# A change to a kernel

A Trainium2 kernel in raw Bass. Each change is traced through the code before it is run; then its result is given, and at the end why.

## The inputs

From the reference program:

~~~python
D_MODEL = 1024
BATCH = 1
SEQ = 512
DEPTH = 2
MEM_LEN = 256
D_FF = ((8 * D_MODEL // 3 + 255) // 256) * 256
D_MIX = D_MODEL
W_A = 3 * D_MIX // 8
W_B = 3 * D_MIX // 8
W_C = D_MIX - W_A - W_B
RG_BLOCK = 64
RG_HEADS = W_A // RG_BLOCK
RG_CONV_K = 4
RG_C = 8.0
GLA_HEADS = 4
GLA_DV = W_B // GLA_HEADS
GLA_DK = GLA_DV // 2
GLA_RANK = 16
GLA_TAU = 16.0
GLA_CHUNK = 64
CONV_K = 31
CONV_GROUPS = 4
XA_HEADS = 4
XA_HEAD_DIM = D_MODEL // XA_HEADS
ALPHA = (2.0 * DEPTH) ** 0.25
BETA = (8.0 * DEPTH) ** -0.25
EPS = 1e-5
SPLIT_SIZES = (W_A, W_A, GLA_HEADS * GLA_DK, GLA_HEADS * GLA_DK, W_B, W_B, GLA_RANK, 2 * W_C)
N_IN_COLS = 2 * W_A + 2 * GLA_HEADS * GLA_DK + 2 * W_B + GLA_RANK + 2 * W_C
kernel_name = "hybrid_rglru_gla_conformer_deepnorm"
~~~

The reference program's inputs, by name, type and shape:

~~~text
x: float32 [1, 512, 1024]
mem: float32 [1, 256, 1024]
ffn1_w_in: float32 [2, 1024, 5632]
ffn1_w_out: float32 [2, 2816, 1024]
ln1_g: float32 [2, 1024]
ln1_b: float32 [2, 1024]
mix_w_in: float32 [2, 1024, 2448]
rg_conv_w: float32 [2, 4, 384]
rg_conv_b: float32 [2, 384]
rg_w_r: float32 [2, 6, 64, 64]
rg_b_r: float32 [2, 384]
rg_w_i: float32 [2, 6, 64, 64]
rg_b_i: float32 [2, 384]
rg_lambda: float32 [2, 384]
gla_w_gate: float32 [2, 16, 192]
gla_b_gate: float32 [2, 192]
gla_norm_g: float32 [2, 96]
cv_dw_w: float32 [2, 31, 256]
cv_dw_b: float32 [2, 256]
cv_gn_g: float32 [2, 256]
cv_gn_b: float32 [2, 256]
mix_w_out: float32 [2, 1024, 1024]
ln2_g: float32 [2, 1024]
ln2_b: float32 [2, 1024]
xa_w_q: float32 [2, 1024, 1024]
xa_w_kv: float32 [2, 1024, 2048]
xa_w_o: float32 [2, 1024, 1024]
ln3_g: float32 [2, 1024]
ln3_b: float32 [2, 1024]
ffn2_w_in: float32 [2, 1024, 5632]
ffn2_w_out: float32 [2, 2816, 1024]
ln4_g: float32 [2, 1024]
ln4_b: float32 [2, 1024]
~~~

## The kernel

This version passes the check below. Parts that the changes do not touch are left out, as marked.

~~~python
import concourse.bass as bass
from concourse import mybir
from contextlib import ExitStack
F32 = mybir.dt.float32
F32R = mybir.dt.float32r
U32 = mybir.dt.uint32
ALU = mybir.AluOpType
ACT = mybir.ActivationFunctionType
AX = mybir.AxisListType
LAYERS = 2
SEQ = 512
D = 1024
MEM = 256
D_FF = 2816
P = 128
KT = D // P
FT = D_FF // P
TT = SEQ // P
ALPHA = (2.0 * LAYERS) ** 0.25
EPS = 1e-5
W_A, W_B, W_C = 384, 384, 256
AT, CT = W_A // P, W_C // P
RG_K, CONV_K = 4, 31
HEADS, DK, DV, RANK, CHUNK = 4, 48, 96, 16, 64
# ... lines 25 to 33 left out
S_IN = (0, 119)
S_OUT = (44, 163)
S_MIX, S_K, S_MIXOUT, S_V, S_Q, S_AO = 60, 79, 87, 95, 103, 111
SLOTS = 179
V_SLOT = 11
# ... lines 39 to 46 left out
def ring(layer, s):
    return (layer * SLOTS + s) % SPLIT
HALF = SEQ // 2
HALVES = (slice(0, HALF), slice(HALF, SEQ))
BY_HALVES = (True, False, True, True)
WHOLE = (KT - 1, KT, KT - 2, KT - 1)
# ... lines 53 to 57 left out
def z_count(layer, n, part):
    return layer * ZS + Z_BASE[n] + part + 1
def sum_count(layer, n, m):
# ... lines 61 to 66 stand in the diff
V_CW = 64
V_CB = V_CW + RG_K * AT
# ... lines 69 to 77 left out
NV = V_GB + CT
VECTOR_LOADS = 4 + HEADS
# ... lines 80 to 87 stand in the diff
             ("ya", 1, 1, ("g", 2)), ("ya", 2, 0, ("ya", 0))]
MIX_SLOT = {(k, i): n if n < V_SLOT else n + 2 for n, (k, i, _, _) in enumerate(MIX_STEPS)}
MIX_BANK = {(k, i): b for k, i, b, _ in MIX_STEPS}
# ... lines 91 to 94 left out
def pieces(s):
    if S_MIXOUT <= s < S_V:
        return 2 + HEADS
    if s - S_MIX == MIX_SLOT["k", 0]:
        return 3
# ... lines 100 to 106 stand in the diff
EV = {e: n + 1 for n, e in enumerate(EVAC)}
MIX_ORDER = [("r", 0), ("r", 1), ("r", 2), ("h", 0), ("h", 1), ("h", 2), ("h", 3),
             ("c", 0), ("c", 1)]
MIXED = [("r", 0), ("r", 1), ("r", 2), ("h", 0), ("h", 1), ("h", 2), ("c", 0), ("c", 1)]
# ... lines 111 to 113 left out
U_SPACE = 1088
SHIFT = U_SPACE + KT * MEM - 6 * SEQ
U_BANK = (6, 7, 4, 5)
def hybrid_decoder(nc, x_in, mem_in, consts_in, vecs_in, mats_in, w_in1, w_out1, w_in2, w_out2,
                   w_mix, w_v, w_mixout, w_kv, w_q, w_o, out):
    ctx = ExitStack()
    with ctx:
        def sb(name, shape, dt=F32):
            return ctx.enter_context(nc.sbuf_tensor(name, shape, dt))
# ... lines 123 to 130 stand in the diff
        work = sb("work", [P, 4, SEQ])
        consts = sb("consts", [P, NC_])
        vecs = sb("vecs", [P, NV])
        mats = sb("mats", [P, 1024])
        small = sb("small", [P, 48])
# ... lines 136 to 143 left out
        with ExitStack() as part:
            tmp = part.enter_context(nc.sbuf_tensor("tmp", [P, 2 * FT * SEQ], F32))
        def overlay(name, at, shape):
            with ExitStack() as part:
                part.enter_context(nc.sbuf_tensor("before_" + name, [P, at], F32))
                return part.enter_context(nc.sbuf_tensor(name, shape, F32R))
# ... lines 150 to 153 left out
        v_hi = overlay("v_hi", 18 * SEQ + SHIFT, [P, 2, D])[:, :, :]
        v_lo = overlay("v_lo", 22 * SEQ + SHIFT, [P, 2, D])[:, :, :]
        q_hi = overlay("q_hi", 26 * SEQ + SHIFT, [P, KT, SEQ])[:, :, :]
# ... lines 157 to 164 stand in the diff
        not_start = consts[:, C_START:C_START + SEQ]
        average = consts[:, C_AVG:C_AVG + 1].to_broadcast([P, P])
        def bank(b, rows=P, cols=SEQ):
            return psum[0:rows, b, 0:cols]
# ... lines 169 to 185 left out
        XA_W, U_W = SEQ + RG_K - 1, SEQ + CONV_K - 1
        u_pad = tmp[:, 0:CT * U_W].rearrange("p (t s) -> p t s", t=CT)
        xa_pad = tmp[:, U_SPACE:U_SPACE + AT * XA_W].rearrange("p (t s) -> p t s", t=AT)
# ... lines 189 to 205 left out
        SCORES = [tiles_of(37, 2), work[:, 0:2, :].rearrange("p t s -> p (t s)")]
# ... lines 207 to 222 left out
        vectors_loaded, mem_loaded = sem("vectors_loaded"), sem("mem_loaded")
# ... lines 224 to 226 left out
        slot_multiplied = sem("slot_multiplied")
        eps_set, block32_set = sem("eps_set"), sem("block32_set")
        x_hi_made = sem("x_hi_made")
        x_split = sem("x_split")
        gate_silu = sem("gate_silu")
        h_made = sem("h_made")
# ... lines 233 to 238 left out
        root_ready = sem("root_ready")
# ... lines 240 to 245 stand in the diff
        xc_ready = sem("xc_ready")
# ... lines 247 to 356 left out
        def _(pool):
            def split(layer, s):
                n = layer * SLOTS + s
                pool.wait_ge(w_hi_made, n + 1)
                width = slot_width(s)
                nc.gpsimd.tensor_tensor(w_lo[:, n % SPLIT, 0:width], raw[:, n % RAW, 0:width],
                                        w_hi[:, n % SPLIT, 0:width].bitcast(F32),
                                        ALU.subtract).then_inc(slot_split, 1)
            def split_first_x():
                for k in range(KT):
                    pool.wait_ge(x_hi_made, k + 1)
                    nc.gpsimd.tensor_tensor(act_lo[:, k, :], x[:, k, :],
                                            act_hi[:, k, :].bitcast(F32),
# ... lines 370 to 386 stand in the diff
            for layer in range(0, LAYERS):
                if layer == 0:
                    slots(layer, 0, 2)
# ... lines 390 to 398 stand in the diff
                    nc.gpsimd.tensor_tensor(act_lo[:, k, :], mixed_tile(k),
                                            act_hi[:, k, :].bitcast(F32),
# ... lines 401 to 407 stand in the diff
                nc.tensor.matmul(o, a_hi, b_hi, start=start, stop=False)
                nc.tensor.matmul(o, a_hi, b_lo, start=False, stop=False)
                return nc.tensor.matmul(o, a_lo, b_hi, start=False, stop=stop)
            def weight(r, u):
                return w_hi[:, r, u * P:(u + 1) * P], w_lo[:, r, u * P:(u + 1) * P]
# ... lines 413 to 416 left out
            def slot_ready(layer, s):
                pe.wait_ge(slot_split, layer * SLOTS + s + 1)
            def tile_of(layer, s, o, operand, n, start=True, stop=True, hi_arrived=None,
                        lo_arrived=None):
                r = ring(layer, s)
                hi_ready(layer, s)
                for k in range(n):
                    hi = weight(r, k)[0]
                    b_hi, b_lo = operand(k)
                    if hi_arrived:
                        hi_arrived(k)
                    nc.tensor.matmul(o, hi, b_hi, start=start and k == 0, stop=False)
                    if lo_arrived:
                        lo_arrived(k)
                    nc.tensor.matmul(o, hi, b_lo, start=False, stop=False)
                slot_ready(layer, s)
                for k in range(n):
                    last = nc.tensor.matmul(o, weight(r, k)[1], operand(k)[0],
                                            start=False, stop=stop and k == n - 1)
                last.then_inc(slot_multiplied, 1)
# ... lines 437 to 454 left out
            def first_pair(layer, s, n, hi_arrived, lo_arrived, act=act):
                slot_ready(layer, s)
                slot_ready(layer, s + 1)
                for k in range(n):
# ... lines 459 to 465 left out
                    for j in range(2):
                        last = nc.tensor.matmul(bank(j), weight(ring(layer, s + j), k)[0], b_lo,
                                                start=False, stop=k == n - 1)
                        if k == n - 1:
                            last.then_inc(slot_multiplied, 1)
            def x_arrived(layer, n):
                return (lambda k: pe.wait_ge(x_hi_made, x_count(layer, n, k)),
                        lambda k: pe.wait_ge(x_split, x_count(layer, n, k)))
# ... lines 474 to 550 stand in the diff
                                            start=start and source is sources[0],
# ... lines 552 to 559 left out
            def stats_rest(layer, n, h):
                cols = tokens_in(n, h)
                rest = range(WHOLE[n], KT) if BY_HALVES[n] else range(KT - 1, KT)
                part = rest[0] + len(rest) * (h + 1) - 1
                pe.wait_ge(z_added, z_count(layer, n, part))
                column_means(mean_of(n, h), [x[:, m, :] for m in rest], cols, False,
                             not BY_HALVES[n])
                pe.wait_ge(z_squared, z_count(layer, n, part))
                column_means(square_mean_of(n, h), [zsq(m) for m in rest], cols, False,
                             True).then_inc(stats_ready, 1)
            def ffn(layer, f, n):
# ... lines 571 to 587 stand in the diff
                    return lambda u: (h_hi[:, FT // 2 * r + u, :], h_lo[:, FT // 2 * r + u, :])
                for m in range(KT - 1):
                    if m >= 2:
# ... lines 591 to 597 stand in the diff
                        w, v = weight(ring(layer, s + r), u)[0], FT // 2 * r + u
                        nc.tensor.matmul(o, w, h_hi[:, v, cols], start=v == 0, stop=False)
                        nc.tensor.matmul(o, w, h_lo[:, v, cols], start=False, stop=False)
                def lo_passes(r, o, cols):
                    for u in range(FT // 2):
                        v = FT // 2 * r + u
                        last = nc.tensor.matmul(o, weight(ring(layer, s + r), u)[1], h_hi[:, v, cols],
                                                start=False, stop=v == FT - 1)
                    return last
                m = KT - 1
# ... lines 608 to 614 stand in the diff
                lo_passes(0, o, a)
                hi_ready(layer, s + 1)
# ... lines 617 to 623 stand in the diff
                hi_passes(0, 4, FT // 2, o, b)
                lo_passes(0, o, b).then_inc(slot_multiplied, 1)
                hi_passes(1, 0, FT // 2, o, b)
                stats_first(layer, n, 1)
                lo_passes(1, o, b).then_inc(slot_multiplied, 1)
# ... lines 629 to 635 left out
            def mixer(layer):
                E = layer * EVACS
                def project(kind, i):
# ... lines 639 to 647 stand in the diff
# ... lines 648 to 738 left out
                def memory_key(m):
                    if m == 0:
                        pe.wait_ge(mem_split, layer + 1)
                    if m < 2:
                        pe.wait_ge(evac, E + EV["ya", m + 1])
                    else:
# ... lines 745 to 753 stand in the diff
                recurrent_gates(1)
                project("k", 0)
# ... lines 756 to 907 left out
        def _(act):
            A = nc.scalar.activation
            def vec(c, rows=P):
                return vecs[0:rows, c:c + 1]
# ... lines 912 to 917 left out
            def w_hi_of(n):
                if n >= SPLIT:
                    act.wait_ge(slot_multiplied, n - SPLIT + 1)
                if n < TOTAL:
                    act.wait_ge(raw_loaded[n % RAW], raw_count(n))
                    width = slot_width(n % SLOTS)
                    A(w_hi[:, n % SPLIT, 0:width], raw[:, n % RAW, 0:width],
                      ACT.Copy).then_inc(w_hi_made, 1)
            def step(layer, s):
                w_hi_of(layer * SLOTS + s + SPLIT)
            w_hi_of(0)
            w_hi_of(1)
# ... lines 930 to 935 stand in the diff
                    act.wait_ge(z_summed, sum_count(layer, n, m - 2))
                A(zsq(m)[:, cols], x[:, m, cols], ACT.Square).then_inc(z_squared, 1)
            def root_table():
                A(small[:, 46:47], small[:, 47:48], ACT.Abs_reciprocal_sqrt)
            def silu_table():
                A(small[:, 46:47], small[:, 47:48], ACT.Silu)
            def square_of_mean(layer, n, h):
                act.wait_ge(stats_ready, group(layer, n, h))
                A(var[:, tokens_in(n, h)], mean_of(n, h), ACT.Square).then_inc(mean_squared, 1)
            def root(layer, n, h):
                act.wait_ge(var_ready, group(layer, n, h))
                A(first_root_of(n, h), var[:, tokens_in(n, h)],
                  ACT.Abs_reciprocal_sqrt).then_inc(root_ready, 1)
            def affine(layer, n, k, cols):
                act.wait_ge(y_centered, x_count(layer, n, k, 1 if cols.start else 0) - KT)
                c = V_LN + 16 * n + k
                return A(x[:, k, cols], x[:, k, cols], ACT.Identity, bias=vec(c + 8), scale=vec(c))
# ... lines 953 to 965 left out
            def scaled_by_halves(layer, n, next_s, square_b):
                square_of_mean(layer, n, 0)
                root(layer, n, 0)
                w_hi_of(next_s)
                scaled_pair(layer, n, 0, 0)
                scaled_pair(layer, n, 0, 2)
                square_b()
                w_hi_of(next_s + 1)
                square_of_mean(layer, n, 1)
                scaled_pair(layer, n, 0, 4)
                root(layer, n, 1)
                scaled_pair(layer, n, 0, 6)
# ... lines 978 to 992 stand in the diff
                s0 = layer * SLOTS + S_OUT[f]
                for m in range(KT - 1):
# ... lines 995 to 1003 stand in the diff
                    return lam[:, n * AT:(n + 1) * AT]
                if part == 0:
                    act.wait_ge(vectors_loaded, (layer + 1) * VECTOR_LOADS * 16)
# ... lines 1007 to 1015 left out
            def mixer(layer):
                def read(kind, i):
                    step(layer, S_MIX + MIX_SLOT[kind, i])
                    return bank(MIX_BANK[kind, i])
# ... lines 1020 to 1048 left out
                def memory_key(m):
                    step(layer, S_K + m)
                    A(k_st[:, m, :], bank((m + 1) % 2, P, MEM), ACT.Copy).then_inc(kv_read, 1)
                def hi(k):
                    kind, i = MIXED[k]
                    if kind == "r":
                        act.wait_ge(rg_mixed, layer * AT + i + 1)
# ... lines 1056 to 1064 stand in the diff
                A(KK[0], read("k", 0), ACT.Copy).then_inc(evac, 1)
# ... lines 1066 to 1143 left out
            def attention(layer):
# ... lines 1145 to 1198 left out
                root_table()
# ... lines 1200 to 1211 stand in the diff
                    "a p n -> (a p) n")).then_inc(vectors_loaded, 16)
                m = mats_in[bass.ds(layer, 1)].rearrange("a p n -> (a p) n")
                act.dma_start(mats[:, 0:2 * AT * P], m[:, 0:2 * AT * P]).then_inc(vectors_loaded, 16)
                act.dma_start(mats[0:DK, 2 * AT * P:],
                              m[0:DK, 2 * AT * P:]).then_inc(vectors_loaded, 16)
# ... lines 1217 to 1229 left out
        def _(dve):
# ... lines 1231 to 1238 left out
            for part in range(4):
                dve.wait_ge(x_loaded[part], 16)
            def vec(c, rows=P):
# ... lines 1242 to 1255 stand in the diff
                    dve.drain()
# ... lines 1257 to 1262 stand in the diff
            def variance(layer, n, h, eps):
# ... lines 1264 to 1266 left out
                V.tensor_scalar(v, v, 0.0, eps, ALU.max, ALU.add).then_inc(var_ready, 1)
            def scale(layer, n, h):
# ... lines 1269 to 1301 left out
            def norm_by_halves(layer, n, eps, added_b):
# ... lines 1303 to 1308 stand in the diff
                    centered_pair(n, h, 2)
                    scale(layer, n, h)
                    normed_pair(n, h, 0)
                    normed_pair(n, h, 2)
# ... lines 1313 to 1339 stand in the diff
                    return lam[:, n * AT:(n + 1) * AT]
# ... lines 1341 to 1362 left out
                V.tensor_scalar(l(12), l(9), -8.0, None, ALU.mult).then_inc(lam_ready, 1)
# ... lines 1364 to 1371 stand in the diff
                                    ALU.mult, ALU.add)
                    for j in range(RG_K - 1):
# ... lines 1374 to 1479 left out
                        gn_scaled, 1)
# ... lines 1481 to 1486 stand in the diff
                    short_conv(t)
                gated_input(0)
                taps(0, 0, 24)
                for g in range(2):
                    decays(g)
                scanned(0)
# ... lines 1493 to 1596 left out
def kernel(**inputs):
# ... lines 1598 to 1601 left out
    L = LAYERS
# ... lines 1603 to 1614 left out
    xa, ya = m[:, :, 0:384], m[:, :, 384:768]
    q, k = m[:, :, 768:960], m[:, :, 960:1152]
    v, g, lrw = m[:, :, 1152:1536], m[:, :, 1536:1920], m[:, :, 1920:1936]
    ca, cg = m[:, :, 1936:2192], m[:, :, 2192:2448]
# ... lines 1619 to 1627 left out
    parts = {"xa": xa, "ya": ya, "k": pairs(k), "q": pairs(q), "g": gg, "ca": ca, "cg": cg}
# ... lines 1629 to 1633 left out
    for n, (kind, i) in enumerate(MIX_ORDER):
        rows, at = {"r": (P, i * P), "h": (DV, W_A + i * DV), "c": (P, W_A + W_B + i * P)}[kind]
# ... lines 1636 to 1643 left out
    vecs = np.zeros((L, P, NV), f32)
# ... lines 1645 to 1692 left out
~~~

## The check

Each version is built for the chip and then run in the instruction-level simulator with its race detector on. The run must end, and the outputs must be finite and agree with the reference within bounds. A version can fail by a data race, a semaphore race, a deadlock, NaN or inf, wrong values, a read of memory that it has not written, or a refusal by the build. The simulator fills memory that was never written with NaN and refuses most reads of bytes that still belong to an earlier tile.

## Change 1, to the kernel above

~~~diff
--- before.py
+++ after.py
@@ -61,6 +61,26 @@
     return layer * SUMS + SUM_BASE[n] + m + 1
 def group(layer, n, h):
     return layer * GROUPS + G_BASE[n] + h + 1
+ROW = SEQ + 2
+RAW_NORMS = (0, 2, 3)
+PART_BASE, PARTS = {0: 0, 2: 9, 3: 19}, 28
+def later(layer, n):
+    return n in RAW_NORMS and (layer, n) != (LAYERS - 1, 3)
+def raw_part(layer, n, k, h=0):
+    part = k if k < WHOLE[n] or h == 0 else KT + k - WHOLE[n]
+    return layer * PARTS + PART_BASE[n] + part + 1
+def raw_norm(layer, n):
+    return layer * len(RAW_NORMS) + RAW_NORMS.index(n)
+def norm_of(layer, f):
+    if f:
+        return layer, 2
+    return (layer - 1, 3) if layer else None
+def hidden_bank(layer, f, i, g):
+    return 2 * ((i + (1 if norm_of(layer, f) else 0)) % 2) + g
+def out_bank(layer, f, m, h=0):
+    if norm_of(layer, f):
+        return 1 if h else 2 + m % 2
+    return 3 if h else m % 2
 def x_count(layer, n, k, h=0):
     return KT + layer * XS + X_BASE[n] + h * KT + k + 1
 V_LN = 0
@@ -80,8 +100,8 @@
 C_ID, C_B64, C_MASK, C_START, C_AVG = 0, 128, 256, 384, 896
 C_ONE = C_O96 = C_START
 NC_ = 897
-MIX_STEPS = [("xa", 0, 0, None), ("xa", 1, 1, None), ("xa", 2, 0, ("xa", 0)),
-             ("cg", 0, 1, ("xa", 1)), ("ca", 0, 2, None), ("k", 0, 0, ("xa", 2)),
+MIX_STEPS = [("xa", 0, 0, None), ("xa", 1, 1, None), ("xa", 2, 0, None),
+             ("cg", 0, 1, None), ("ca", 0, 2, None), ("k", 0, 0, ("xa", 2)),
              ("k", 1, 1, ("cg", 0)), ("q", 0, 0, ("k", 0)), ("q", 1, 1, ("k", 1)),
              ("cg", 1, 0, ("q", 0)), ("ca", 1, 3, None), ("g", 0, 1, ("q", 1)),
              ("g", 1, 0, ("cg", 1)), ("g", 2, 1, ("g", 0)), ("ya", 0, 0, ("g", 1)),
@@ -100,7 +120,7 @@
     return HEADS if s - S_MIX in [MIX_SLOT["g", j] for j in range(DVT)] else 1
 def raw_count(n):
     return 16 * sum(pieces(i % SLOTS) for i in range(n % RAW, n + 1, RAW))
-EVAC = ([("xa", 0), ("xa", 1), ("xa", 2), ("cg", 0), ("k", 0), ("k", 1), ("q", 0), ("q", 1),
+EVAC = ([("xa", 2), ("cg", 0), ("k", 0), ("k", 1), ("q", 0), ("q", 1),
          ("cg", 1)] + [("v", t) for t in range(4)] +
         [("g", 0), ("g", 1), ("g", 2), ("ya", 0), ("ya", 1), ("ya", 2)])
 EVACS = len(EVAC)
@@ -123,8 +143,8 @@
         def sem(name):
             return ctx.enter_context(nc.semaphore(name))
         x = sb("x", [P, KT, SEQ])
-        act_hi = sb("act_hi", [P, KT, SEQ], F32R)
-        act_lo = sb("act_lo", [P, KT, SEQ], F32R)
+        acts_hi = sb("acts_hi", [P, KT, ROW], F32R)
+        acts_lo = sb("acts_lo", [P, KT, ROW], F32R)
         raw = sb("raw", [P, RAW, UNITS * P])
         w_hi = sb("w_hi", [P, SPLIT, UNITS * P], F32R)
         w_lo = sb("w_lo", [P, SPLIT, UNITS * P], F32R)
@@ -157,8 +177,19 @@
         q_lo = overlay("q_lo", 34 * SEQ + SHIFT, [P, KT, SEQ])[:, :, :]
         pT_hi = overlay("pT_hi", 4 * SEQ, [P, 2, SEQ])[:, :, :]
         pT_lo = overlay("pT_lo", 14 * SEQ + SHIFT, [P, 2, SEQ])[:, :, :]
+        z2_hi = overlay("z2_hi", 4 * SEQ, [P, KT, ROW])[:, :, :]
+        z2_lo = overlay("z2_lo", 4 * SEQ + KT * ROW, [P, KT, ROW])[:, :, :]
+        x0_hi = overlay("x0_hi", 28 * SEQ, [P, KT, SEQ])[:, :, :]
+        x0_lo = overlay("x0_lo", 36 * SEQ, [P, KT, SEQ])[:, :, :]
+        x3_hi = overlay("x3_hi", 6 * SEQ, [P, KT, SEQ])[:, :, :]
+        x3_lo = overlay("x3_lo", 14 * SEQ, [P, KT, SEQ])[:, :, :]
         region_end = ctx.enter_context(nc.sbuf_tensor("region", [P, 2 * FT * SEQ], F32))
         psum = ctx.enter_context(nc.psum_tensor("psum", [P, 8, SEQ], F32))
+        act_hi, act_lo = acts_hi[:, :, 0:SEQ], acts_lo[:, :, 0:SEQ]
+        RAW_Z = {0: (acts_hi, acts_lo), 2: (z2_hi, z2_lo), 3: (acts_hi, acts_lo)}
+        NORMED = {0: (x0_hi, x0_lo), 1: (act_hi, act_lo), 2: (act_hi, act_lo), 3: (x3_hi, x3_lo)}
+        sums = small[:, 0:4]
+        minus_sums = small[:, 4:6]
         ident = consts[:, C_ID:C_ID + P]
         block64 = consts[:, C_B64:C_B64 + P]
         score_mask = consts[:, C_MASK:C_MASK + P].bitcast(U32)
@@ -240,6 +271,10 @@
         half_done = sem("half_done")
         mean_squared = sem("mean_squared")
         y_centered = sem("y_centered")
+        raw_hi_made, raw_lo_made = sem("raw_hi_made"), sem("raw_lo_made")
+        raw_sums_read = sem("raw_sums_read")
+        raw_normed = sem("raw_normed")
+        x_returned = sem("x_returned")
         evac = sem("evac")
         lam_log, lam_q, lam_tanh, lam_ready = (sem("lam_log"), sem("lam_q"), sem("lam_tanh"),
                                                sem("lam_ready"))
@@ -370,17 +405,20 @@
                                             ALU.subtract).then_inc(x_split, 1)
             def split_x(layer, n, h, k):
                 cols = HALVES[h]
+                hi, lo = NORMED[n]
                 pool.wait_ge(x_hi_made, x_count(layer, n, k + 1, h))
-                nc.gpsimd.tensor_tensor(act_lo[:, k:k + 2, cols], x[:, k:k + 2, cols],
-                                        act_hi[:, k:k + 2, cols].bitcast(F32),
+                nc.gpsimd.tensor_tensor(lo[:, k:k + 2, cols], x[:, k:k + 2, cols],
+                                        hi[:, k:k + 2, cols].bitcast(F32),
                                         ALU.subtract).then_inc(x_split, 2)
             def after_norm(layer, s, x_layer, n):
                 split(layer, s)
-                split_x(x_layer, n, 0, 0)
                 split(layer, s + 1)
-                for h in range(2):
-                    for k in range(0 if h else 2, KT, 2):
-                        split_x(x_layer, n, h, k)
+                for k in range(0, KT, 2):
+                    split_x(x_layer, n, 0, k)
+                split(layer, s + 2)
+                for k in range(0, KT, 2):
+                    split_x(x_layer, n, 1, k)
+                split(layer, s + 3)
             def slots(layer, s0, s1):
                 for s in range(s0, s1):
                     split(layer, s)
@@ -390,9 +428,9 @@
                     split_first_x()
                 else:
                     after_norm(layer, 0, layer - 1, 3)
-                slots(layer, 2, S_MIX)
+                slots(layer, 4 if layer else 2, S_MIX)
                 after_norm(layer, S_MIX, layer, 0)
-                slots(layer, S_MIX + 2, S_K + 2)
+                slots(layer, S_MIX + 4, S_K + 2)
                 for k in range(AT):
                     split(layer, S_K + 2 + k)
                     pool.wait_ge(mixed_hi, layer * MIXT + k + 1)
@@ -401,7 +439,7 @@
                                             ALU.subtract).then_inc(mixed_split, 1)
                 slots(layer, S_K + 2 + AT, S_IN[1])
                 after_norm(layer, S_IN[1], layer, 2)
-                slots(layer, S_IN[1] + 2, SLOTS)
+                slots(layer, S_IN[1] + 4, SLOTS)
         @block.tensor
         def _(pe):
             def passes(o, a_hi, a_lo, b_hi, b_lo, start, stop):
@@ -474,77 +512,68 @@
             def first_x():
                 return (lambda k: pe.wait_ge(x_hi_made, k + 1),
                         lambda k: pe.wait_ge(x_split, k + 1))
-            def first_pair_by_halves(layer, s, x_layer, n):
-                def hi_by_hi(g, k, cols, start=False):
-                    nc.tensor.matmul(psum[:, g, cols], weight(ring(layer, s + g), k)[0],
-                                     act_hi[:, k, cols],
-                                     start=start, stop=False)
-                def lo_by_hi(g, k, cols):
-                    nc.tensor.matmul(psum[:, g, cols], weight(ring(layer, s + g), k)[1],
-                                     act_hi[:, k, cols],
-                                     start=False, stop=False)
-                def hi_by_lo(g, k, cols, stop=False):
-                    return nc.tensor.matmul(psum[:, g, cols], weight(ring(layer, s + g), k)[0],
-                                            act_lo[:, k, cols],
-                                            start=False, stop=stop)
-                def x_hi(h, k):
-                    pe.wait_ge(x_hi_made, x_count(x_layer, n, k + 1, h))
-                def x_lo(h, k):
-                    pe.wait_ge(x_split, x_count(x_layer, n, k + 1, h))
-                a, b = HALVES
+            def raw_pair(layer, s, x_layer, n):
+                z_hi, z_lo = RAW_Z[n]
+                def half(j, h, between=None):
+                    r = ring(layer, s + j)
+                    cols = slice(HALF, ROW) if h else HALVES[0]
+                    o = psum[:, 2 * j + h, 0:HALF + 2 * h]
+                    for k in range(KT):
+                        pe.wait_ge(raw_hi_made, raw_part(x_layer, n, k, h))
+                        nc.tensor.matmul(o, weight(r, k)[0], z_hi[:, k, cols],
+                                         start=k == 0, stop=False)
+                        nc.tensor.matmul(o, weight(r, k)[1], z_hi[:, k, cols],
+                                         start=False, stop=False)
+                        pe.wait_ge(raw_lo_made, raw_part(x_layer, n, k, h))
+                        last = nc.tensor.matmul(o, weight(r, k)[0], z_lo[:, k, cols],
+                                                start=False, stop=k == KT - 1)
+                        if between and k == 5:
+                            between()
+                    return last
+                slot_ready(layer, s)
+                half(0, 0, lambda: stats_rest(x_layer, n, 1))
+                half(0, 1).then_inc(slot_multiplied, 1)
+                slot_ready(layer, s + 1)
+                half(1, 0)
+                half(1, 1).then_inc(slot_multiplied, 1)
+            def pair_by_halves(layer, s, outs, x_layer, n):
+                x_hi, x_lo = NORMED[n]
+                def hi_by_hi(j, h):
+                    cols = HALVES[h]
+                    for k in range(KT):
+                        pe.wait_ge(x_hi_made, x_count(x_layer, n, k // 2 * 2 + 1, h))
+                        nc.tensor.matmul(outs[j][:, cols], weight(ring(layer, s + j), k)[0],
+                                         x_hi[:, k, cols], start=h == 0 and k == 0, stop=False)
+                def lo_by_hi(j, h):
+                    cols = HALVES[h]
+                    for k in range(KT):
+                        nc.tensor.matmul(outs[j][:, cols], weight(ring(layer, s + j), k)[1],
+                                         x_hi[:, k, cols], start=False, stop=False)
+                def hi_by_lo(j, h):
+                    cols = HALVES[h]
+                    for k in range(KT):
+                        pe.wait_ge(x_split, x_count(x_layer, n, k // 2 * 2 + 1, h))
+                        last = nc.tensor.matmul(outs[j][:, cols], weight(ring(layer, s + j), k)[0],
+                                                x_lo[:, k, cols], start=False,
+                                                stop=h == 1 and k == KT - 1)
+                    return last
                 hi_ready(layer, s)
-                for k in range(0, 4, 2):
-                    x_hi(0, k)
-                    for u in range(k, k + 2):
-                        hi_by_hi(0, u, a, start=u == 0)
-                    slot_ready(layer, s)
-                    for u in range(k, k + 2):
-                        lo_by_hi(0, u, a)
-                stats_rest(x_layer, n, 1)
+                pe.wait_ge(raw_sums_read, 2 * raw_norm(x_layer, n) + 1)
+                hi_by_hi(0, 0)
+                hi_by_lo(0, 0)
+                slot_ready(layer, s)
+                lo_by_hi(0, 0)
                 hi_ready(layer, s + 1)
-                for k in range(4):
-                    hi_by_hi(1, k, a, start=k == 0)
-                for k in range(0, 4, 2):
-                    x_lo(0, k)
-                    for u in range(k, k + 2):
-                        hi_by_lo(0, u, a)
-                        hi_by_lo(1, u, a)
-                for k in range(4, KT, 2):
-                    x_hi(0, k)
-                    for u in range(k, k + 2):
-                        hi_by_hi(0, u, a)
-                        lo_by_hi(0, u, a)
-                        hi_by_hi(1, u, a)
+                hi_by_hi(1, 0)
+                hi_by_lo(1, 0)
+                hi_by_hi(0, 1)
+                lo_by_hi(0, 1)
+                hi_by_lo(0, 1).then_inc(slot_multiplied, 1)
                 slot_ready(layer, s + 1)
-                for k in range(KT):
-                    lo_by_hi(1, k, a)
-                for k in range(4, KT, 2):
-                    x_lo(0, k)
-                    for u in range(k, k + 2):
-                        hi_by_lo(0, u, a)
-                for k in range(0, KT, 2):
-                    x_hi(1, k)
-                    for u in range(k, k + 2):
-                        hi_by_hi(0, u, b)
-                        lo_by_hi(0, u, b)
-                        hi_by_hi(1, u, b)
-                    if k >= 4:
-                        for u in range(k, k + 2):
-                            hi_by_lo(1, u, a)
-                    if k:
-                        x_lo(1, k - 2)
-                        for u in range(k - 2, k):
-                            hi_by_lo(0, u, b)
-                for k in range(KT // 2):
-                    lo_by_hi(1, k, b)
-                x_lo(1, KT - 2)
-                hi_by_lo(0, KT - 2, b)
-                hi_by_lo(0, KT - 1, b, stop=True).then_inc(slot_multiplied, 1)
-                for k in range(KT // 2, KT):
-                    lo_by_hi(1, k, b)
-                for k in range(KT):
-                    last = hi_by_lo(1, k, b, stop=k == KT - 1)
-                last.then_inc(slot_multiplied, 1)
+                lo_by_hi(1, 0)
+                hi_by_hi(1, 1)
+                lo_by_hi(1, 1)
+                hi_by_lo(1, 1).then_inc(slot_multiplied, 1)
             def column_means(o, sources, cols, start, stop):
                 for source in sources:
                     last = nc.tensor.matmul(o, average, source[:, cols],
@@ -571,17 +600,27 @@
                 base = layer * (2 * FT) + f * FT
                 def pair(i):
                     s = S_IN[f] + 2 * i
-                    if i >= 2:
+                    outs = [bank(hidden_bank(layer, f, i, g)) for g in range(2)]
+                    if raw and i == 1:
+                        pair_by_halves(layer, s, outs, *raw)
+                        return
+                    if raw and i == 2:
+                        pe.wait_ge(raw_sums_read, 2 * raw_norm(*raw) + 2)
+                    elif i >= 2:
                         pe.wait_ge(gate_silu, base + i - 1)
                         pe.wait_ge(h_made, base + i - 1)
+                    if raw and not f and i == 3:
+                        pe.wait_ge(x_returned, 2 * layer)
+                    operand = normed if raw and not f and i == 2 else act
                     for g in range(2):
-                        tile_of(layer, s + g, bank(2 * (i % 2) + g), act, KT)
-                if f == 0 and layer == 0:
+                        tile_of(layer, s + g, outs[g], operand, KT)
+                def normed(k):
+                    return x3_hi[:, k, :], x3_lo[:, k, :]
+                raw = norm_of(layer, f)
+                if raw:
+                    raw_pair(layer, S_IN[f], *raw)
+                else:
                     first_pair(layer, S_IN[f], KT, *first_x())
-                elif f == 0:
-                    first_pair_by_halves(layer, S_IN[f], layer - 1, 3)
-                else:
-                    first_pair_by_halves(layer, S_IN[f], layer, 2)
                 for i in range(1, FT):
                     pair(i)
                 def hidden(r):
@@ -591,7 +630,8 @@
                         pe.wait_ge(z_added, z_count(layer, n, m - 2))
                     for r in range(2):
                         pe.wait_ge(h_split, base + (r + 1) * FT // 2)
-                        tile_of(layer, S_OUT[f] + 2 * m + r, bank(m % 2), hidden(r), FT // 2,
+                        tile_of(layer, S_OUT[f] + 2 * m + r, bank(out_bank(layer, f, m)),
+                                hidden(r), FT // 2,
                                 r == 0, r == 1)
                 def hi_passes(r, u0, u1, o, cols):
                     for u in range(u0, u1):
@@ -608,7 +648,7 @@
                 s = S_OUT[f] + 2 * m
                 a, b = HALVES
                 pe.wait_ge(z_added, z_count(layer, n, m - 2))
-                o = psum[:, m % 2, a]
+                o = psum[:, out_bank(layer, f, m), a]
                 hi_ready(layer, s)
                 hi_passes(0, 0, FT // 2, o, a)
                 slot_ready(layer, s)
@@ -617,7 +657,7 @@
                 hi_passes(1, 0, FT // 2, o, a)
                 slot_ready(layer, s + 1)
                 lo_passes(1, o, a).then_inc(half_done, 1)
-                o = psum[:, 3, b]
+                o = psum[:, out_bank(layer, f, m, 1), b]
                 hi_passes(0, 0, 4, o, b)
                 stats_first(layer, n, 0)
                 stats_rest(layer, n, 0)
@@ -639,9 +679,16 @@
                     free = BANK_FREE[kind, i]
                     if free:
                         pe.wait_ge(evac, E + EV[free])
-                    if kind == "ca":
+                    if (kind, i) == ("ca", 0):
+                        pe.wait_ge(raw_sums_read, 2 * raw_norm(layer, 0) + 2)
+                    if (kind, i) == ("ca", 1):
                         pe.wait_ge(xc_ready, layer * AT + AT)
-                    tile_of(layer, S_MIX + MIX_SLOT[kind, i], bank(MIX_BANK[kind, i]), act, KT)
+                    if (kind, i) == ("k", 0):
+                        pe.wait_ge(x_returned, 2 * layer + 1)
+                    tile_of(layer, S_MIX + MIX_SLOT[kind, i], bank(MIX_BANK[kind, i]),
+                            normed if (kind, i) == ("ca", 0) else act, KT)
+                def normed(k):
+                    return x0_hi[:, k, :], x0_lo[:, k, :]
                 def recurrent_gates(t):
                     pe.wait_ge(xc_ready, layer * AT + t + 1)
                     for g in range(2):
@@ -745,9 +792,8 @@
                         pe.wait_ge(kv_read, layer * 12 + m - 1)
                     tile_of(layer, S_K + m, bank((m + 1) % 2, P, MEM),
                             lambda k: (mem_hi[:, k, :], mem_lo[:, k, :]), KT)
-                first_pair_by_halves(layer, S_MIX, layer, 0)
-                project("xa", 2)
-                project("cg", 0)
+                raw_pair(layer, S_MIX, layer, 0)
+                pair_by_halves(layer, S_MIX + 2, [bank(0), bank(1)], layer, 0)
                 pe.wait_ge(vectors_loaded, (layer + 1) * VECTOR_LOADS * 16)
                 project("ca", 0)
                 recurrent_gates(0)
@@ -930,6 +976,14 @@
             for k in range(KT):
                 act.wait_ge(x_loaded[k // 2], 16)
                 A(act_hi[:, k, :], x[:, k, :], ACT.Copy).then_inc(x_hi_made, 1)
+            def raw_hi(layer, n, m, cols):
+                c = V_LN + 16 * n
+                z_hi = RAW_Z[n][0]
+                if m == 0:
+                    A(z_hi[:, :, SEQ:ROW],
+                      vecs[:, c:c + 2 * KT].rearrange("p (w k) -> p k w", w=2), ACT.Copy)
+                A(z_hi[:, m, cols], x[:, m, cols], ACT.Identity,
+                  scale=vec(c + m)).then_inc(raw_hi_made, 1)
             def square(layer, n, m, part, cols):
                 act.wait_ge(z_added, z_count(layer, n, part))
                 if m >= 2:
@@ -978,15 +1032,76 @@
                 for k in range(0, KT, 2):
                     scaled_pair(layer, n, 1, k)
                 silu_table()
+            def scaled_later(layer, n, next_s, square_b, to):
+                hi = NORMED[n][0]
+                def affines(h, k):
+                    affine(layer, n, k, HALVES[h])
+                    affine(layer, n, k + 1, HALVES[h])
+                def copied(h, k):
+                    cols = HALVES[h]
+                    A(hi[:, k:k + 2, cols], x[:, k:k + 2, cols], ACT.Copy).then_inc(x_hi_made, 2)
+                def sums_of(j):
+                    act.wait_ge(slot_multiplied, next_s + j + 1)
+                    o = to(j)
+                    A(sums[:, 2 * j:2 * j + 2], psum[:, 2 * j + 1, HALF:HALF + 2], ACT.Copy)
+                    A(o[:, HALVES[0]], psum[:, 2 * j, HALVES[0]], ACT.Copy)
+                    A(o[:, HALVES[1]], psum[:, 2 * j + 1, HALVES[0]],
+                      ACT.Copy).then_inc(raw_sums_read, 1)
+                square_of_mean(layer, n, 0)
+                root(layer, n, 0)
+                w_hi_of(next_s)
+                affines(0, 0)
+                affines(0, 2)
+                square_b()
+                w_hi_of(next_s + 1)
+                if n != 2:
+                    act.wait_ge(slot_multiplied, next_s)
+                copied(0, 0)
+                copied(0, 2)
+                square_of_mean(layer, n, 1)
+                affines(0, 4)
+                root(layer, n, 1)
+                affines(0, 6)
+                act.drain()
+                copied(0, 4)
+                copied(0, 6)
+                for k in range(0, KT, 2):
+                    affines(1, k)
+                    act.drain()
+                    copied(1, k)
+                    if k == 0:
+                        sums_of(0)
+                        w_hi_of(next_s + 2)
+                    if k == 4:
+                        w_hi_of(next_s + 3)
+                sums_of(1)
+                silu_table()
+            def returned(n, parts):
+                for part in parts:
+                    back, k = (act_hi, act_lo)[part // 4], part % 4 * 2
+                    last = A(back[:, k:k + 2, :], NORMED[n][part // 4][:, k:k + 2, :], ACT.Copy)
+                return last
             def ffn(layer, f, n):
                 base = layer * (2 * FT) + f * FT
                 s0 = layer * SLOTS + S_IN[f]
+                raw = norm_of(layer, f)
                 for i in range(FT):
+                    if raw and i == 0:
+                        act.wait_ge(raw_normed, raw_norm(*raw) + 1)
+                        A(work[:, 0, :], work[:, 0, :], ACT.Silu,
+                          bias=sums[:, 1:2]).then_inc(gate_silu, 1)
+                        continue
                     w_hi_of(s0 + 2 * i + SPLIT)
                     if i >= 2:
                         act.wait_ge(h_made, base + i - 1)
-                    A(work[:, i % 2, :], bank(2 * (i % 2)), ACT.Silu).then_inc(gate_silu, 1)
+                    if raw and not f and i == 1:
+                        act.wait_ge(x_split, x_count(*raw, KT - 1, 1))
+                        returned(3, range(0, 4))
+                    A(work[:, i % 2, :], bank(hidden_bank(layer, f, i, 0)),
+                      ACT.Silu).then_inc(gate_silu, 1)
                     w_hi_of(s0 + 2 * i + 1 + SPLIT)
+                    if raw and not f and i == 1:
+                        returned(3, range(4, 8)).then_inc(x_returned, 1)
                     if f == 0 and i in (4, 5):
                         decay_rates(layer, i - 4)
                 root_table()
@@ -995,9 +1110,22 @@
                     for r in range(2):
                         w_hi_of(s0 + 2 * m + r + SPLIT)
                     square(layer, n, m, m, slice(0, SEQ))
+                    if later(layer, n):
+                        raw_hi(layer, n, m, slice(0, SEQ))
                 square(layer, n, KT - 1, KT - 1, HALVES[0])
-                scaled_by_halves(layer, n, s0 + 16,
-                                 lambda: square(layer, n, KT - 1, KT, HALVES[1]))
+                if not later(layer, n):
+                    scaled_by_halves(layer, n, s0 + 16,
+                                     lambda: square(layer, n, KT - 1, KT, HALVES[1]))
+                    return
+                raw_hi(layer, n, KT - 1, HALVES[0])
+                def square_b():
+                    square(layer, n, KT - 1, KT, HALVES[1])
+                    raw_hi(layer, n, KT - 1, HALVES[1])
+                if f:
+                    scaled_later(layer, n, s0 + 16, square_b, lambda j: work[:, 3 * j, :])
+                else:
+                    scaled_later(layer, n, s0 + 16, square_b,
+                                 lambda j: xa_pad[:, j, RG_K - 1:])
             def decay_rates(layer, part):
                 lm = vecs[:, V_LAM:V_LAM + AT]
                 def l(n):
@@ -1056,9 +1184,12 @@
                     if kind == "h":
                         act.wait_ge(head_mixed, layer * DVT + i + 1)
                     A(act_hi[:, k, :], mixed_tile(k), ACT.Copy).then_inc(mixed_hi, 1)
-                for t in range(AT):
-                    A(xa_pad[:, t, RG_K - 1:], read("xa", t), ACT.Copy).then_inc(evac, 1)
+                act.wait_ge(x_split, x_count(layer, 0, KT - 1, 1))
+                returned(0, range(0, 4))
+                A(xa_pad[:, 2, RG_K - 1:], read("xa", 2), ACT.Copy).then_inc(evac, 1)
+                returned(0, range(4, 6))
                 A(CC[0], read("cg", 0), ACT.Sigmoid).then_inc(evac, 1)
+                returned(0, range(6, 8)).then_inc(x_returned, 1)
                 step(layer, S_MIX + MIX_SLOT["ca", 0])
                 rg_sigmoids(0)
                 rg_sigmoids(1)
@@ -1200,12 +1331,16 @@
                 for m in range(KT - 2):
                     step(layer, S_AO + m)
                     square(layer, 2, m, m, slice(0, SEQ))
-                square(layer, 2, KT - 2, KT - 2, HALVES[0])
-                square(layer, 2, KT - 1, KT - 1, HALVES[0])
+                    raw_hi(layer, 2, m, slice(0, SEQ))
+                for m in range(KT - 2, KT):
+                    square(layer, 2, m, m, HALVES[0])
+                    raw_hi(layer, 2, m, HALVES[0])
                 def square_b():
                     for i in range(2):
                         square(layer, 2, KT - 2 + i, KT + i, HALVES[1])
-                scaled_by_halves(layer, 2, layer * SLOTS + S_IN[1], square_b)
+                        raw_hi(layer, 2, KT - 2 + i, HALVES[1])
+                scaled_later(layer, 2, layer * SLOTS + S_IN[1], square_b,
+                             lambda j: work[:, 3 * j, :])
             for layer in range(0, LAYERS):
                 act.drain()
                 act.dma_start(vecs[:, :], vecs_in[bass.ds(layer, 1)].rearrange(
@@ -1242,14 +1377,27 @@
                 return vecs[0:rows, c:c + 1]
             def done(layer, s):
                 dve.wait_ge(slot_multiplied, layer * SLOTS + s + 1)
-            def residual(layer, n, s0, per_tile, alpha, between=None):
+            def raw_lo(layer, n, m, h, cols):
+                c = V_LN + 16 * n
+                z_hi, z_lo = RAW_Z[n]
+                dve.wait_ge(raw_hi_made, raw_part(layer, n, m, h))
+                if m == 0:
+                    V.tensor_tensor(z_lo[:, :, SEQ:ROW],
+                                    vecs[:, c:c + 2 * KT].rearrange("p (w k) -> p k w", w=2),
+                                    z_hi[:, :, SEQ:ROW].bitcast(F32), ALU.subtract)
+                V.scalar_tensor_tensor(z_lo[:, m, cols], x[:, m, cols], vec(c + m),
+                                       z_hi[:, m, cols].bitcast(F32), ALU.mult,
+                                       ALU.subtract).then_inc(raw_lo_made, 1)
+            def residual(layer, n, s0, per_tile, alpha, between=None, at=lambda m: m % 2):
                 dve.drain()
                 V.memset(work[:, 0:2, :], 0.0)
+                if later(layer, n):
+                    dve.wait_ge(vectors_loaded, (layer + 1) * VECTOR_LOADS * 16)
                 for m in range(WHOLE[n]):
                     if between and m in between:
                         between[m]()
                     done(layer, s0 + (m + 1) * per_tile - 1)
-                    V.scalar_tensor_tensor(x[:, m, :], x[:, m, :], alpha, bank(m % 2), ALU.mult,
+                    V.scalar_tensor_tensor(x[:, m, :], x[:, m, :], alpha, bank(at(m)), ALU.mult,
                                            ALU.add).then_inc(z_added, 1)
                     if m == KT - 1:
                         return
@@ -1257,6 +1405,8 @@
                     V.tensor_tensor(zsum, zsum, x[:, m, :], ALU.add)
                     dve.wait_ge(z_squared, z_count(layer, n, m))
                     V.tensor_tensor(zsqsum, zsqsum, zsq(m), ALU.add).then_inc(z_summed, 1)
+                    if later(layer, n):
+                        raw_lo(layer, n, m, 0, slice(0, SEQ))
             def half_added(m, b, cols, alpha):
                 V.scalar_tensor_tensor(x[:, m, cols], x[:, m, cols], alpha, psum[:, b, cols],
                                        ALU.mult, ALU.add).then_inc(z_added, 1)
@@ -1303,6 +1453,9 @@
                 for h in range(2):
                     if h:
                         added_b()
+                    if later(layer, n):
+                        for m in range(WHOLE[n], KT):
+                            raw_lo(layer, n, m, h, HALVES[h])
                     dve.wait_ge(mean_squared, group(layer, n, h))
                     variance(layer, n, h, eps)
                     centered_pair(n, h, 0)
@@ -1313,27 +1466,46 @@
                     for k in range(4, KT, 2):
                         centered_pair(n, h, k)
                         normed_pair(n, h, k)
+            def normed_sums(layer, n, j, to):
+                dve.wait_ge(raw_sums_read, 2 * raw_norm(layer, n) + j + 1)
+                t = to.rearrange("p (h s) -> p h s", h=2)
+                V.tensor_scalar(minus_sums[:, j:j + 1], sums[:, 2 * j:2 * j + 1], -1.0, None,
+                                ALU.mult)
+                dve.drain()
+                V.scalar_tensor_tensor(t, psum[:, 6:8, HALVES[0]], minus_sums[:, j:j + 1], t,
+                                       ALU.mult, ALU.add)
+                dve.drain()
+                return V.tensor_tensor(t, t, psum[:, 4:6, HALVES[0]], ALU.mult)
             def ffn(layer, f, n):
                 base = layer * (2 * FT) + f * FT
+                raw = norm_of(layer, f)
+                if raw:
+                    normed_sums(*raw, 0, work[:, 0, :]).then_inc(raw_normed, 1)
+                    normed_sums(*raw, 1, work[:, 3, :])
+                    dve.drain()
                 for i in range(FT):
                     h, hi, lo = work[:, 2 + i % 2, :], h_hi[:, i, :], h_lo[:, i, :]
                     done(layer, S_IN[f] + 2 * i + 1)
                     dve.wait_ge(gate_silu, base + i + 1)
-                    V.tensor_tensor(h, work[:, i % 2, :], bank(2 * (i % 2) + 1),
-                                    ALU.mult).then_inc(h_made, 1)
+                    if raw and i == 0:
+                        V.scalar_tensor_tensor(h, work[:, 3, :], sums[:, 3:4], work[:, 0, :],
+                                               ALU.add, ALU.mult).then_inc(h_made, 1)
+                    else:
+                        V.tensor_tensor(h, work[:, i % 2, :], bank(hidden_bank(layer, f, i, 1)),
+                                        ALU.mult).then_inc(h_made, 1)
                     dve.drain()
                     V.tensor_copy(hi, h)
                     dve.drain()
                     V.tensor_tensor(lo, h, hi.bitcast(F32), ALU.subtract).then_inc(h_split, 1)
                     if f == 0 and i == 5:
                         decay_rates(layer)
-                residual(layer, n, S_OUT[f], 2, 2 * ALPHA)
+                residual(layer, n, S_OUT[f], 2, 2 * ALPHA, at=lambda m: out_bank(layer, f, m))
                 m = KT - 1
                 dve.wait_ge(half_done, layer * HALF_TILES + HALF_BASE[n] + 1)
-                half_added(m, m % 2, HALVES[0], 2 * ALPHA)
+                half_added(m, out_bank(layer, f, m), HALVES[0], 2 * ALPHA)
                 def added_b():
                     done(layer, S_OUT[f] + 2 * KT - 1)
-                    half_added(m, 3, HALVES[1], 2 * ALPHA)
+                    half_added(m, out_bank(layer, f, m, 1), HALVES[1], 2 * ALPHA)
                 norm_by_halves(layer, n, 4 * EPS, added_b)
             def decay_rates(layer):
                 def l(n):
@@ -1364,8 +1536,9 @@
             def mixer(layer):
                 E = layer * EVACS
                 def short_conv(t):
-                    dve.wait_ge(evac, E + EV["xa", t])
                     total = bank(SHORT_BANK)
+                    if t == 2:
+                        dve.wait_ge(evac, E + EV["xa", t])
                     dve.drain()
                     V.tensor_scalar(total, xa_pad[:, t, RG_K - 1:],
                                     vec(V_CW + (RG_K - 1) * AT + t), vec(V_CB + t),
@@ -1481,6 +1654,11 @@
                 dve.wait_ge(vectors_loaded, (layer + 1) * VECTOR_LOADS * 16)
                 V.memset(xa_pad[:, :, 0:RG_K - 1], 0.0)
                 V.memset(u_pad[:, :, 0:CONV_K - 1], 0.0)
+                for t in range(2):
+                    to = xa_pad[:, t, RG_K - 1:]
+                    normed_sums(layer, 0, t, to)
+                    dve.drain()
+                    V.tensor_scalar(to, to, sums[:, 2 * t + 1:2 * t + 2], None, ALU.add)
                 V.memset(SCORES[0], 0.0)
                 V.memset(SCORES[1], 0.0)
                 for t in range(AT):
~~~

### Trace

1. Hunks in order.
- Helpers: ROW = 514, part, norm and bank counters.
- MIX_STEPS and EVAC: xa 0 and xa 1 lose their evacuations.
- act_hi/lo become views of acts_hi/lo, 514 columns wide.
- New overlays z2, x0, x3 in the `tmp` region; sums and minus_sums in `small`.
- Five new semaphores.
- Pool: split_x writes NORMED; after_norm covers four slots.
- PE: raw_pair and pair_by_halves replace first_pair_by_halves; ffn, output and mixer banks and waits change.
- ACT: raw_hi, scaled_later, returned; ffn, mixer and attention use them.
- DVE: raw_lo, normed_sums; residual, ffn, short_conv and the mixer start change.

2. Region extents in float columns; the region has 2*22*512 = 22528.
- z2: 2048 + 2*8*514 = 10272.
- x3: 3072 to 11264.
- x0_hi: 14336 to 18432. x0_lo: 18432 to 22528, exactly the end.
- acts_hi/lo grow by 64 bytes each, which is small.

3. Raw part counters. Norm 0 has WHOLE 7: parts 0 to 7, then k=7 with h=1 gives 8, so nine. Norm 2 has WHOLE 6: base 9, with h=1 k=6,7 giving 8 and 9, so ten, ending at 18. Norm 3: 19 to 27. PARTS 28 fits. ACT issues 6a, 7a, 6b, 7b for norm 2, and DVE follows `for m in range(WHOLE[n], KT)` per half, so the orders agree.

4. Weight ring. The initial `w_hi_of(0)`, `w_hi_of(1)`, followed by `w_hi_of(s0 + 2 * i + SPLIT)`, give SPLIT = 2. After norm 0, next_s = 44+16 = 60. scaled_later makes slots 60, 61, 62, 63; slot 62 needs count 61, which raw_pair's first slot gives, and slot 63 needs 62. Then `read("xa", 2)` makes 64. In ffn, i=0 skips its two and i=1 makes s0+4. Pool's after_norm splits s to s+3 and slots resumes at +4. Is there a cycle? Pool's h=1 splits sit behind split(s+2), whose w_hi comes after sums_of(0), which needs only raw_pair's first slot. raw_pair needs raw parts, not x_split. No cycle here.

5. Does stats_rest for half 1 block raw_pair? It runs after k=5 of half(0,0) and needs square_b, which ACT reaches after affines(0,2). Those need DVE's first-half norm, whose raw_lo needs raw_hi of tile 7a, issued before scaled_later. This closes.

6. Banks. raw_pair uses `2 * j + h`: 0 to 3, with 258 columns at most. pair_by_halves writes banks 0 and 1 after `raw_sums_read, 2 * raw_norm + 1`; that increment is on the third copy of sums_of(0), after banks 0 and 1 are read. Its first matmul per bank has start at h=0, k=0; the Trainium skill's PSUM page says this clears the bits of the whole bank, so the second half first overwrites and then adds. Bank 2 (ca 0, or i=2) waits for +2. For i=3, h_made base+2 covers i=1. No bank fault.

7. Arithmetic. Columns 512 and 513 hold gamma and beta, so the product gives W·gamma in sums[0] and W·beta in sums[1]. normed_sums forms (t - mean*Wgamma)*root, and the beta term comes through bias or the final add. Each DVE instruction has one PSUM tensor. The definitions of mean and root (banks 6:8 and 4:6) are left out, so that placing is not checked.

8. Overlay write against FFN reads. `act.wait_ge(slot_multiplied, next_s)` precedes copied(0,0), so all hidden reads are finished before x0 or x3 is written. For norm 2, NORMED is act_hi, and w_hi_of(next_s+1) waits for the same count. z2 crosses pT and v_hi, but is written only after an S_AO tile, later than those products on PE. These close as far as the operands are printed.

9. Who else touches x0's bytes at the mixer's start? x0_lo is tiles 36 to 43. DVE's mixer begins with the pads, the two normed_sums and then `V.memset(SCORES[0], 0.0)`, and `SCORES = [tiles_of(37, 2), ...]`. tiles_of is left out. Can its base avoid the overlap? xa_pad ends at 1088+3*515 = 2633; starting the tiles there would put the end at 2633+39*512 = 22601, beyond 22528. Two tiles numbered 37 in a 44-tile region can be shifted up by at most five and still lie inside x0_lo. Plain numbering gives columns 18944 to 19968, which are x0_lo tiles k=1 and k=2.

10. Is that memset ordered after x0_lo's users? DVE's last semaphore wait before it is normed_sums(…, 1): `raw_sums_read` 2*raw_norm+2, i.e. 2 in layer 0. ACT gives that after copied(1,6) and sums_of(1). It covers raw_pair on PE and copies to x0_hi. It does not cover:
- Pool's split_x(…, 1, 0) and (…, 1, 2), which write x0_lo tiles 0 to 3 and wait only on x_hi_made and their weight slots.
- PE's `hi_by_lo(0, 1)` and `hi_by_lo(1, 1)`, which read x0_lo.
- PE's `project("ca", 0)`, operand `normed`, which itself waits for the same raw_sums_read value and then reads all eight x0_lo tiles.
- ACT's `returned(0, range(4, 6))`, which reads x0_lo tiles 0 to 3 into act_lo.

11. Could another chain order them? DVE waits for neither slot_multiplied of slot 64 nor x_returned nor x_split here. `vectors_loaded` is a DMA count from the layer's start. The other engines wait for nothing that DVE issues after the memset before these reads. ca 0 and the memset hang from one shared event, with no edge between them. In the old code the split went to act_lo, so tiles 37 and 38 were free at this point; the new placement removes that.

12. Remaining places. For x3, i=2 reads normed, and `x_returned` at 2*layer = 2 gates i=3 in layer 1: layer 0's mixer gives 1 and this return gives 2, so the count fits. The mixer in layer 1 waits for 3. h_hi tiles 0, 1 and 2 lie in 0 to 3 SEQ, under x3's start at 6*SEQ. If hidden tile i is at i*SEQ, i=6 writes tile 6 only after pair 6 on PE, later than pair 2 and the return. If h_lo starts at 22*SEQ, x3 ends exactly there. In mixer use of x0_hi, other early temporaries are left out.

13. copied(0,0) has no drain after affines(0,2), but Square, raw_hi and a weight copy intervene. The Trainium skill's Vector page measures that one intervening op removes the stale read on DVE; for ACT it does not say so, so this stays a minor risk.

14. Weighing: counters, banks and slots close. The one fault that does not is DVE's SCORES[0] memset against x0_lo, written by Pool and read by PE and ACT, met in layer 0's mixer on any schedule since no edge exists. Zeroing low parts might shift values little, but the detector should report the unordered access first. The reservation is that tiles_of is not printed. The forecast is a data race in SBUF.

Verdict before the run: it fails with a data race (chance of passing: 17 in 100).

### Result

The version failed with a data race.

~~~text
RaceCondition: Single-core race (core 0)
READ(x) without proper synchronization with prior op WRITE(x) which is Activation instruction #132, but this READ is only synchronized with Activation instructions through #130.
Prior Instruction I-14708 : ACT Activation wait:S[y_centered]>=1 out=[dt.float32@x_set:[[4096, 128], [1, 256]]] in=[dt.float32@x_set:[[4096, 128], [1, 256]], dt.float32@vecs_set+8:[[159, 128], [1, 1]], dt.float32@vecs_set:[[159, 128], [1, 1]], 0] func=ActivationFunctionType.Identity 
Current Instruction I-14723 : ACT Activation out=[dt.float32r@x0_hi_set:[[4096, 128], [512, 2], [1, 256]]] in=[dt.float32@x_set:[[4096, 128], [512, 2], [1, 256]], 0, 1, 0] func=ActivationFunctionType.Copy  update:S[x_hi_made]+=2
~~~

## Trying a fix

Step 13 found it: `copied(0, 0)` (I-14723) reads `x` after `affine`'s write #132 (I-14708), synchronized only through #130; it needs `act.drain()`. Two later faults are mended too: step 10's `SCORES[0]` memset, likely overlapping `x0_lo`, and ACT's `raw_normed` target, 2 where DVE gives 1.

~~~diff
--- before.py
+++ after.py
@@ -1057,4 +1057,5 @@
                 if n != 2:
                     act.wait_ge(slot_multiplied, next_s)
+                act.drain()
                 copied(0, 0)
                 copied(0, 2)
@@ -1088,5 +1089,5 @@
                 for i in range(FT):
                     if raw and i == 0:
-                        act.wait_ge(raw_normed, raw_norm(*raw) + 1)
+                        act.wait_ge(raw_normed, 2 * layer + f)
                         A(work[:, 0, :], work[:, 0, :], ACT.Silu,
                           bias=sums[:, 1:2]).then_inc(gate_silu, 1)
@@ -1660,4 +1661,6 @@
                     dve.drain()
                     V.tensor_scalar(to, to, sums[:, 2 * t + 1:2 * t + 2], None, ALU.add)
+                done(layer, S_MIX + MIX_SLOT["ca", 0])
+                dve.wait_ge(x_returned, 2 * layer + 1)
                 V.memset(SCORES[0], 0.0)
                 V.memset(SCORES[1], 0.0)
~~~

The drain completes both first affine pairs before either copy. Only `ffn` raises `raw_normed`, so `2 * layer + f` gives its true targets 1, 2 and 3. The memset now follows `ca` 0 and the return of `x0`; neither needs later DVE work in the printed lines, so no cycle appears. The main risk is unprinted placements, such as `CC[0]` written by ACT while `ca` 0 may still read `x0`, or the use of `small`. Chance of passing: 62 in 100.

The patched version passed the check.

The pass confirms the drain for the reported race; the patched version was not run on a chip. The three hunks ran together, so neither the `raw_normed` target nor the `SCORES` waits is proven alone, and the memset's overlap stays a guess at `tiles_of`. The patch cures the fault and keeps the change, but both waits also hold `short_conv`, whose overlap with `ca` 0 is given up.

## Why change 1 failed

Between two ScalarE compute instructions, as here, a read after write needs a drain or a wait that implies the write's completion; issue order is not enough. The rule comes from the message and from the pass with the drain. The waits in `square_b()`, `w_hi_of(next_s + 1)` and `act.wait_ge(slot_multiplied, next_s)` cover only ACT work earlier than `affines`. Before the change these lines went through `scaled_pair`, whose left-out body likely held the order.

The second rule, by the code and not by a run of its own: a wait's target may count only increments that can come without that wait having passed. `raw_norm` numbers norm 0 too, while the mixer's `normed_sums` calls raise nothing.

Whether a chip is harmed by the reported race is unclear. The Trainium skill's VectorE page measures stale reads between consecutive operations, a ScalarE accumulator output used as `scale` among them; the relief by one intervening operation was measured on DVE, and here the operations between are on ACT.

The trace in hindsight. The forecast of a data race was right, but by a wrong main cause: steps 9 to 11 blamed the `SCORES[0]` memset, which was not reported first. Step 13 found the real missing drain and called it "a minor risk". Step 14 is false: "counters, banks and slots close". `raw_normed` gets no increment from the mixer, so by the code layer 0's second ffn would wait for ever (not run alone); the patched version lowers the target. "The one fault that does not" falls with it. The memset race is likely but not run alone, and rests on the left-out `tiles_of`; the patched version orders the memsets after `ca` 0 and `x_returned`.

To carry over. When writes without an increment are followed by copies that read them on the same engine, look for a drain, or a wait that implies the writes' completion, before every copy group, the first included. When a semaphore's target is numbered over several norms, count an increment for each norm.
